# A change to a kernel

A Trainium2 kernel in raw Bass. Each change is traced through the code before it is run; then its result is given, and at the end why.

## The inputs

From the reference program:

~~~python
D_MODEL = 2048
BATCH = 1
SEQ = 256
DEPTH = 2
HEAD_DIM = 128
MIX_WIDTH = 2048
Q_BLOCK = 128
ROPE_THETA = 10000.0
EPS = 1e-6
MASKED = -1e30
FORCED = 1e9
NSA_HEADS = 8
NSA_KV_GROUPS = 2
NSA_CMP_LEN = 32
NSA_CMP_STRIDE = 16
NSA_CMP_HIDDEN = 256
NSA_SEL_LEN = 64
NSA_SEL_TOPN = 16
NSA_WINDOW = 512
DIFF_HEADS = 4
DIFF_QK_DIM = 64
DIFF_V_DIM = 128
DSA_HEADS = 12
DSA_KV_HEADS = 4
IDX_HEADS = 16
IDX_DIM = 64
DSA_TOPK_MAX = 256
MEM_HEADS = 4
MEM_LEN = 256
EVEN_SPLITS = (
    NSA_HEADS * HEAD_DIM,
    6 * NSA_KV_GROUPS * HEAD_DIM,
    NSA_HEADS * 3,
    NSA_HEADS * HEAD_DIM,
    DIFF_HEADS * 2 * DIFF_QK_DIM,
    DIFF_HEADS * 2 * DIFF_QK_DIM,
    DIFF_HEADS * DIFF_V_DIM,
    DIFF_HEADS * DIFF_V_DIM,
    MEM_HEADS * HEAD_DIM,
    MEM_HEADS * HEAD_DIM,
)
EVEN_IN = sum(EVEN_SPLITS)
ODD_IN = sum(ODD_SPLITS)
N_MIXERS = 2
N_ATTN_LAYERS = (DEPTH + N_MIXERS - 1) // N_MIXERS
N_RNN_LAYERS = DEPTH // N_MIXERS
GRID_W = 64
N_KV_HEADS = 4
CONV_W = 4
def setup_inputs(seed=0):
    out = dict(first_inputs(seed))
    for name, value in second_inputs(seed + 1).items():
        if name != "x":
            out[name + "_2"] = value
    return out
def setup_inputs(seed=0):
    import zlib
    import numpy as np
    out = dict(_drawn_inputs(seed))
    spreads = {}
    factors = {'mem_norm_gain': 8.0,
     'mem_qk_gain': 8.0,
     'nsa_qk_gain': 8.0,
     'diff_qk_gain': 4.472,
     'diff_lambda': 5.586,
     'diff_subln_gain': 4.977,
     'dsa_qk_gain': 8.0,
     'norm_mix_2': 3.554,
     'norm_ffn_2': 2.804,
     'attn_q_gain_2': 8.0,
     'attn_k_gain_2': 8.0,
     'rnn_b_a_2': 49.386,
     'rnn_b_i_2': 36.29,
     'rnn_conv_b_2': 3.407}
    for name, (base, spread) in spreads.items():
        noise = np.random.default_rng([zlib.crc32(name.encode()), seed]).standard_normal(out[name].shape)
        drawn = base * np.exp(spread * noise) if base else spread * noise
        out[name] = __import__('jax').numpy.asarray(drawn.astype(out[name].dtype))
    for name, factor in factors.items():
        out[name] = (out[name] * factor).astype(out[name].dtype)
    return out
~~~

## The kernel

This version passes the check below. Parts that the changes do not touch are left out, as marked.

~~~python
import math
from contextlib import ExitStack
import numpy as np
import concourse.bass as bass
import concourse.mybir as mybir
F32 = mybir.dt.float32
F32R = mybir.dt.float32r
BF16 = mybir.dt.bfloat16
ACT = mybir.ActivationFunctionType
ALU = mybir.AluOpType
AX = mybir.AxisListType.X
P = 128
T = 256
# ... lines 14 to 18 left out
DH = 128
NSA_H, NSA_G = 8, 2
NSA_R = NSA_H // NSA_G
DIFF_H, DIFF_D = 4, 64
# ... lines 23 to 26 left out
GQA_H, GQA_G = 16, 4
CMP_LEN, CMP_STRIDE, CMP_HID = 32, 16, 256
NCMP = (T - CMP_LEN) // CMP_STRIDE + 1
D_FF = 5632
FT = D_FF // P
CHUNK = 512
RAW = 4
# ... lines 34 to 38 left out
EVEN = dict(q=0, kc=1024, vc=1280, ks=1536, vs=1792, kw=2048, vw=2304, g=2560, z=2584,
            bq=3608, bk=4120, bv=4632, bz=5144, mq=5656, mz=6168)
# ... lines 41 to 54 left out
LAMBDA_INIT = 0.8 - 0.6 * math.exp(-0.3 * 0)
# ... lines 56 to 79 left out
    for half, tag in ((64, "128"), (32, "64")):
        put("cos" + tag, np.cos(angles(tok, half)))
        put("sin" + tag, np.sin(angles(tok, half)))
    last = np.zeros((64,), np.int64)
# ... lines 84 to 94 left out
class Signal:
    def __init__(self, ctx, nc, name, step=1):
        self.sem = ctx.enter_context(nc.semaphore(name))
        self.base = 0
        self.step = step
    def at(self, n):
        return (self.base + n) * self.step
    def advance(self, n):
        self.base += n
    def mark(self):
        return Mark(self.sem, self.base, self.step)
class Mark:
    def __init__(self, sem, base, step):
        self.sem, self.base, self.step = sem, base, step
    def at(self, n):
        return (self.base + n) * self.step
class Chain:
    def __init__(self, ctx, nc, name):
        self.sem = ctx.enter_context(nc.semaphore(name))
# ... lines 114 to 120 left out
def build(nc, i, out):
    ctx = ExitStack()
    with ctx:
# ... lines 124 to 128 left out
        def take(name, shape, dt=F32, offset=None):
# ... lines 130 to 157 left out
        e.CB, _ = take("causal_bf16", [P, P], BF16)
        e.IB, _ = take("ident_bf16", [P, P], BF16)
        e.NB, nb_off = take("topk_bias_bf16", [P, MT, T], BF16)
        e.LAM, _ = take("lambda", [P, 8])
# ... lines 162 to 184 left out
        e.turned = lambda q: e.PR[:, q % 2, (2048, 3608)[q // 2]:(2048, 3608)[q // 2] + 4 * T]
        e.PS = ctx.enter_context(nc.psum_tensor("psum", [P, 8, 512], F32))
# ... lines 187 to 198 left out
        e.s_hroot = Signal(ctx, nc, "s_hroot")
        e.s_hnorm = Signal(ctx, nc, "s_hnorm")
        e.s_roped = Signal(ctx, nc, "s_roped")
        e.s_turned = Signal(ctx, nc, "s_turned")
        e.s_quarterturned = Signal(ctx, nc, "s_quarterturned")
# ... lines 204 to 209 stand in the diff
        e.s_inverse = Signal(ctx, nc, "s_inverse")
        e.s_factor = Signal(ctx, nc, "s_factor")
        e.s_pturned = Signal(ctx, nc, "s_pturned")
        e.s_pcopied = Signal(ctx, nc, "s_pcopied")
        e.s_pv = Signal(ctx, nc, "s_pv")
# ... lines 215 to 226 left out
        e.s_first = Signal(ctx, nc, "s_first")
# ... lines 228 to 291 left out
        e.v_chain, e.a_chain, e.p_chain = (Chain(ctx, nc, f"s_{n}_chain") for n in ("vector", "scalar", "pool"))
# ... lines 293 to 297 left out
        flow.add(Gemm, evac="kv", prep=Summed(e, GC_MEM, [e.s_early] + [e.s_memt[b // 2] for b in range(1, 8)], STREAM), beside=Constants(e))
        even = Even(e)
        flow.add(Gemm, evac="proj", prep=Given(e, e.X[:], GC_NORM, e.s_x, [e.s_xt[b // 2] for b in range(8)], GIVEN_LEAD), post=even.heads, beside=even)
        flow.add(Gemm, evac="resid", prep=LateGated(e, even, [(EVEN["q"], EVEN["z"], 1024), (EVEN["bq"], EVEN["bz"], 512),
                                                              (EVEN["mq"], EVEN["mz"], 512)], MIXED_LEAD))
        odd = Odd(e)
        flow.add(Gemm, evac="proj", prep=Norm(e, e.X[:], GC_NORM + KT, lead=CHUNK_LEAD, quarters=(0, 1, 2)), post=odd.heads, beside=odd)
        flow.add(Gemm, evac="resid", prep=LateGated(e, odd, [(ODD["q"], ODD["z"], 1536), (ODD["mq"], ODD["mz"], 512)]))
        gqa = Gqa(e)
        flow.add(Gemm, evac="proj", prep=Norm(e, e.X[:], GC_MIX, lead=CHUNK_LEAD, quarters=(0, 1, 2)), post=gqa.heads, beside=gqa)
        proj = flow.stages[-1]
        flow.add(Gemm, evac="resid", prep=GqaTurn(e, gqa, proj), beside=GqaLate(gqa, proj.granules), order=LATE_QUARTER)
        flow.add(FfnUp, prep=Norm(e, e.X[:], GC_FFN, lead=CHUNK_LEAD, quarters=(0, 1, 2)))
        flow.add(FfnDown)
        rnn = Recurrent(e)
        flow.add(Gemm, evac="xy", prep=Norm(e, e.X[:], GC_MIX + KT, lead=HALF_LEAD), beside=rnn)
        flow.add(Gemm, evac="resid", prep=RnnTurn(e, rnn))
        flow.add(FfnUp, prep=Norm(e, e.X[:], GC_FFN + KT, lead=CHUNK_LEAD, quarters=(0, 1, 2)))
# ... lines 316 to 322 left out
        return dict(first=CHUNK, view=lambda c, q: v[:, q, :, bass.ds(c * CHUNK, CHUNK)])
    def chunked(w, chunks):
        v = w.rearrange("(q k p) n -> p q k n", p=P, k=4)
        return dict(first=chunks[0][1], chunks=chunks, view=lambda c, q: v[:, q, :, chunks[c][0]:chunks[c][0] + chunks[c][1]])
# ... lines 327 to 344 left out
def load(e, sp, g, dst, src, k=None):
    slot = k
# ... lines 347 to 349 left out
    sp.dma_start(dst, src).then_inc(e.s_load[slot].sem, 16)
# ... lines 351 to 357 left out
def arrived(e, eng, slot, rounds):
    eng.wait_ge(e.s_load[slot].sem, e.s_load[slot].at(rounds))
# ... lines 360 to 400 left out
class Stage:
# ... lines 402 to 413 left out
    def split_hi(self, act, j, slot, rounds, n=GRAN):
        e = self.e
        if not self.opening(j):
            act.wait_ge(self.load[slot].sem, self.load[slot].at(rounds))
        for b in range(2):
            if self.opening(j):
                self.prep.turn_hi(act, 0, (b,))
                if b == 0:
                    act.wait_ge(e.s_opening.sem, e.s_opening.at(1))
                    e.nc.scalar.activation(e.WH[0][:, 0:n // 4], e.RAW[0][:, 0:n // 4], ACT.Copy).then_inc(e.s_openhi.sem, 1)
                    act.wait_ge(e.s_opening_next.sem, e.s_opening_next.at(1))
                    e.nc.scalar.activation(e.WH[0][:, n // 4:n // 2], e.RAW[0][:, n // 4:n // 2], ACT.Copy).then_inc(self.hi.sem, 1)
# ... lines 426 to 430 left out
            e.nc.scalar.activation(e.WH[(2 * slot + b) % HL][:, 0:n // 2], e.RAW[slot][:, b * n // 2:(b + 1) * n // 2],
                                   ACT.Copy).then_inc(self.hi.sem, 1)
    def split_lo(self, dve, j, slot, n=GRAN, between=None):
# ... lines 434 to 458 left out
class Gemm(Stage):
    def __init__(self, e, prev, evac, prep=None, post=None, beside=None, order=()):
# ... lines 461 to 467 left out
        self.kind, self.post, self.last = evac, post, n - 1
# ... lines 469 to 474 left out
        self.evac = e.s_evac.mark()
# ... lines 476 to 483 left out
        at = 2 * ((self.first_bank + c) % 2)
# ... lines 485 to 489 left out
    def sync(self, sp):
        e = self.e
        for j, (c, q) in enumerate(self.order):
# ... lines 493 to 497 left out
            if self.opening(j):
                dst = e.RAW[0][:].rearrange("p (k n) -> p k n", n=w)
                for k, part in enumerate((e.s_opening, e.s_opening_next)):
                    sp.dma_start(dst[:, k:k + 1], self.view(c, q)[:, k:k + 1]).then_inc(part.sem, 16)
                self.prev.second(sp)
                sp.dma_start(dst[:, 2:4], self.view(c, q)[:, 2:4]).then_inc(e.s_load[0].sem, 16)
            elif not self.fetched(j):
                load(e, sp, self.g0 + j, e.RAW[j % 4][:, 0:4 * w].rearrange("p (k n) -> p k n", n=w), self.view(c, q), j % 4)
    def evacuate(self, eng, c):
# ... lines 507 to 509 left out
        if self.kind in ("proj", "xy", "kv"):
            if self.kind == "kv":
                dst = e.KV[:, c // 2][:, :, c % 2 * CHUNK:c % 2 * CHUNK + w]
            elif self.kind == "xy":
                dst = self.beside.tokens(c)
            else:
                dst = e.PR[:, :, x0:x0 + w]
# ... lines 517 to 584 left out
        for part in (self.prep, self.beside, self.post):
# ... lines 586 to 625 left out
class First(Stage):
# ... lines 627 to 631 left out
    def before_load(self, sp, j):
        e, i = self.e, self.e.i
        if j == 0:
            sp.dma_start(e.turned(0)[:, 0:2 * T], i["mem_turned"][:, 0:2 * T]).then_inc(e.s_early.sem, 16)
        if 0 < j < 4:
            sp.dma_start(e.turned(j), i["mem_turned"][:, 4 * j * T:4 * (j + 1) * T]).then_inc(e.s_memt[j].sem, 16)
        if j == 6:
            sp.dma_start(e.CT[:, P:CT_N], i["consts"][:, P:CT_N]).then_inc(e.s_const.sem, 16)
        if 8 <= j < 12:
# ... lines 641 to 645 left out
            sp.dma_start(e.turned(q), i["x_turned"][:, 4 * q * T:4 * (q + 1) * T]).then_inc(e.s_xt[q].sem, 16)
# ... lines 647 to 650 left out
    def second(self, sp):
        e = self.e
        sp.dma_start(e.turned(0)[:, 2 * T:4 * T], e.i["mem_turned"][:, 2 * T:4 * T]).then_inc(e.s_memt[0].sem, 16)
# ... lines 654 to 668 left out
class Constants:
# ... lines 670 to 685 left out
    def pool(self, pool):
# ... lines 687 to 691 left out
        for at, src in self.row_loads:
            pool.dma_start(e.G[:, at:at + src.shape[1]], src.to_broadcast([P, src.shape[1]])).then_inc(e.s_rows.sem, 16)
# ... lines 694 to 697 left out
    def scalar(self, act, s):
# ... lines 699 to 701 left out
        if s == self.LAMBDA:
            act.wait_ge(e.s_setup.sem, e.s_setup.at(1))
            nc.scalar.activation(e.LAM[:, 2:4], e.LAM[:, 0:2], ACT.Exp).then_inc(e.s_setup.sem, 1)
    def vector(self, dve, s):
        e, nc, ch = self.e, self.e.nc, self.e.v_chain
        if s == self.COPY:
# ... lines 708 to 711 left out
            ch(dve, nc.vector.tensor_copy(e.CB[:], e.CT[:, CT["causal"]:CT["causal"] + P]))
            ch(dve, nc.vector.tensor_copy(e.IB[:], e.CT[:, 0:P]))
            for at, n, f in ((GROW["mem"], DH, DH ** -0.5), (GROW["mem"] + 2 * DH, DH, DH ** -0.5),
                             (GROW["nsa"], DH, DH ** -0.5), (GROW["diff"], DIFF_D, DIFF_D ** -0.5),
                             (GROW["dsa"], DH, DH ** -0.5), (GROW["aq"], DH, DH ** -0.5),
                             (GROW["subln"], DH, 1.0 - LAMBDA_INIT)):
                ch(dve, nc.vector.tensor_scalar(e.G[:, at:at + n], e.G[:, at:at + n], float(f), None, ALU.mult))
            lam = e.G[:, GROW["lam"]:GROW["lam"] + 256].rearrange("p (a b d) -> p a b d", a=2, b=2)
            ch(dve, nc.vector.tensor_tensor(e.STAT[:, 0:128].rearrange("p (a d) -> p a d", a=2), lam[:, :, 0, :], lam[:, :, 1, :], ALU.mult))
            nc.vector.tensor_reduce(e.LAM[:, 0:2], e.STAT[:, 0:128].rearrange("p (a d) -> p a d", a=2), AX, ALU.add).then_inc(e.s_setup.sem, 1)
# ... lines 722 to 729 stand in the diff
        self.out, self.evac = e.s_out.mark(), prev.evac
        e.s_out.advance(4)
    def sync(self, sp):
        e = self.e
        dst = e.out[0].rearrange("(m p) d -> p m d", p=P)
        for part, (m, lo, hi) in enumerate(((slice(0, MT), 0, 2), (slice(0, 1), 2, 4), (slice(1, 2), 2, 3), (slice(1, 2), 3, 4))):
            cols = slice(lo * CHUNK, hi * CHUNK)
            sp.wait_ge(self.evac.sem, self.evac.at(part + 1))
            sp.dma_start(dst[:, m, cols], e.X[:, m, cols]).then_inc(self.out.sem, 16)
# ... lines 739 to 747 left out
        self.banks, self.mid_tensor, self.before = banks, mid_tensor, before
# ... lines 749 to 758 left out
class Turn:
# ... lines 760 to 763 left out
        self.turned, self.ahi, self.alo = e.s_turned.mark(), e.s_ahi.mark(), e.s_alo.mark()
# ... lines 765 to 770 left out
    def turn(self, pe, q):
        e = self.e
        for k in range(4 * q, 4 * q + 4):
            self.ready(pe, k)
            b = k // 2
            before = [x for x in range(b) if self.banks[x] == self.banks[b]]
            if k % 2 == 0 and before and before[-1] // 2 not in self.quarters:
                pe.wait_ge(self.alo.sem, self.alo.at(before[-1] + 1))
# ... lines 779 to 781 left out
            if k % 2:
                last.then_inc(self.turned.sem, 1)
# ... lines 784 to 790 left out
        if self.lead is not None and q in self.lead.mid_tensor:
            self.turn(pe, self.lead.mid_tensor[q])
    def after_tensor(self, pe, q):
        if self.lead is not None and q in self.lead.late_tensor:
# ... lines 795 to 802 left out
        if self.lead is not None and q in self.lead.late_halves:
# ... lines 804 to 811 left out
        if self.lead is not None and q in self.lead.late_halves:
# ... lines 813 to 827 left out
    def source(self, eng, b):
        eng.wait_ge(self.turned.sem, self.turned.at(b + 1 - 2 * len(self.quarters)))
# ... lines 830 to 859 left out
class Norm(Turn):
# ... lines 861 to 868 left out
    def source(self, eng, b):
        q = b // 2
        if q in self.quarters:
            eng.wait_ge(self.qturned.sem, self.qturned.at(self.quarters.index(q) + 1))
# ... lines 873 to 877 left out
    def blocks(self, dve, j):
        e = self.e
        for q, first, count in self.quarters and BLOCK_SLOTS[self.slots].get(j, ()):
            if first == 0:
                dve.wait_ge(*self.final[q])
            for n in range(first, first + count):
                rows, cols = divmod(n, 4)
                src = self.src[32 * rows:32 * rows + 32, :, q * CHUNK:(q + 1) * CHUNK].rearrange("p m (k x c) -> p m k x c", k=4, x=4)[:, :, :, cols, :]
                dst = e.XB[32 * cols:32 * cols + 32, 4 * q:4 * q + 4, :].rearrange("p k (m x t) -> p m k x t", m=MT, x=4)[:, :, :, rows, :]
# ... lines 887 to 909 left out
    def after_lo(self, dve, q):
        super().after_lo(dve, q)
        e = self.e
        if q == 3:
# ... lines 914 to 916 left out
            e.nc.vector.reciprocal(e.RS[:], self.rt).then_inc(self.scaled.sem, 1)
# ... lines 918 to 933 left out
class Summed(Given):
# ... lines 935 to 956 left out
    def sum_lo(self, dve, j):
# ... lines 958 to 962 left out
        if j == self.MEAN:
# ... lines 964 to 966 left out
            e.nc.vector.reciprocal(e.RS[:], self.rt).then_inc(self.scaled.sem, 1)
# ... lines 968 to 978 left out
        tiles = [val + t * P for val, gate, w in parts for t in range(w // P)]
# ... lines 980 to 984 left out
        self.evac, self.chunks = prev.evac, prev.chunks
# ... lines 986 to 998 left out
def heads(view, at, n, w=DH):
    return view[:, :, at:at + n * w].rearrange("p m (h d) -> p m h d", h=n)
class Heads:
# ... lines 1002 to 1004 left out
        self.evac, self.square, self.hsquare, self.hmean, self.hroot, self.hnorm = (
            s.mark() for s in (e.s_evac, e.s_square, e.s_hsquare, e.s_hmean, e.s_hroot, e.s_hnorm))
        self.chunks = [[] for _ in chunks]
        of = lambda x: [c for c, (x0, w) in enumerate(chunks) if x0 <= x < x0 + w][0]
        for col, count, w, gain, rot in groups:
# ... lines 1010 to 1038 left out
        out, at = [], c0
# ... lines 1040 to 1053 left out
        at = 64 + (job["index"] % 5 * 3 + kind) * 16
        return self.e.STAT[:, at:at + n]
    def scalar(self, act, c, q):
        e = self.e
        jobs = self.of(c)
        if q == 1 and jobs:
            act.wait_ge(self.evac.sem, self.evac.at(c + 1))
            if jobs[0]["index"]:
                act.wait_ge(self.hmean.sem, self.hmean.at(jobs[0]["index"]))
# ... lines 1063 to 1068 left out
        if q == 2:
            for job in jobs:
                act.wait_ge(self.hmean.sem, self.hmean.at(job["index"] + 1))
                e.nc.scalar.activation(self.stat(job, 1), self.stat(job, 0), ACT.Sqrt).then_inc(self.hroot.sem, 1)
    def vector(self, dve, c, q):
        e = self.e
        ch = e.v_chain
        for job in self.of(c):
            h, w = job["v"].shape[2:]
            if q == 1:
                dve.wait_ge(self.hsquare.sem, self.hsquare.at(job["index"] + 1))
# ... lines 1080 to 1082 left out
            if q == 2:
                dve.wait_ge(self.hroot.sem, self.hroot.at(job["index"] + 1))
# ... lines 1085 to 1094 left out
    def pool(self, pool):
        e = self.e
        ch = e.p_chain
        mult = lambda out, a, b: e.nc.gpsimd.tensor_tensor(out, a, b, ALU.mult)
        for n, job in enumerate(self.jobs):
# ... lines 1100 to 1105 left out
            else:
                pool.wait_ge(self.hnorm.sem, self.hnorm.at(job["index"] + 1))
# ... lines 1108 to 1124 left out
            elif job["rot"] is not None:
                if job["gain"] is not None:
                    ch(pool, last)
                cos, sin, pairs = job["rot"]
                half = w // (2 * pairs)
# ... lines 1130 to 1171 left out
def tab(e, name, pairs, a, half, h):
    t = e.CT[:, CT[name]:CT[name] + MT * pairs * half].rearrange("p (m a d) -> p m a d", m=MT, a=pairs)[:, :, a, :]
    return t.unsqueeze(2).to_broadcast([P, MT, h, half])
class Pairs:
    TURN, VALUES, STATS = 1, 2, 304
    def __init__(self, e, turns, pairs, E, PT):
        self.e, self.turns, self.pairs, self.E, self.PT = e, turns, pairs, E, PT
        self.at = {p["slot"]: n for n, p in enumerate(pairs)}
        self.order = sorted(turns)
        self.hturned, self.hcopied, self.score, self.negmax, self.exp, self.clamped, self.inverse, self.factor, self.pturned, self.pcopied, \
# ... lines 1182 to 1192 stand in the diff
    def final(self, slot):
        return self.stored.sem, self.stored.at(1 + max(n for s, n in self.at.items() if s <= slot))
    def turned(self, x):
        k = max(k for k, s in enumerate(self.order) if x in self.turns[s]["cols"])
        return self.hcopied.sem, self.hcopied.at(k + 1)
# ... lines 1198 to 1203 stand in the diff
        return self.e.PS[:, 5, :].rearrange("p (i k) -> p i k", i=2)[:, :, 0:self.pairs[n]["keys"]]
    def O(self, n):
        return self.e.PS[:, 6, 0:T].rearrange("p (i d) -> p i d", i=2)
# ... lines 1207 to 1217 stand in the diff
    def sync(self, sp, s):
        pass
    def pool(self, pool):
        pass
    def tensor(self, pe, s):
        e, nc = self.e, self.e.nc
        if s in self.turns:
            t, k = self.turns[s], self.order.index(s)
# ... lines 1226 to 1233 left out
            last.then_inc(self.hturned.sem, 1)
        if s in self.at:
            n = self.at[s]
            p = self.pairs[n]
            for ready in p["scores"]:
# ... lines 1239 to 1250 stand in the diff
            pe.wait_ge(self.pcopied.sem, self.pcopied.at(n + 1))
            if n:
# ... lines 1253 to 1273 stand in the diff
            n = self.at[s - 2]
            act.wait_ge(self.negmax.sem, self.negmax.at(n + 1))
            if n:
                act.wait_ge(self.pturned.sem, self.pturned.at(n))
            for i in range(2):
                nc.scalar.activation(self.E[:, i, 0:self.pairs[n]["keys"]], self.S(n)[:, i, :], ACT.Exp, bias=self.col(0, n)[:, i:i + 1],
                                     accum_out=self.col(1, n)[:, i:i + 1]).then_inc(self.exp.sem, 1)
        if s - 2 - self.TURN in self.at:
            n = self.at[s - 2 - self.TURN]
            act.wait_ge(self.pturned.sem, self.pturned.at(n + 1))
            self.copy(act, n)
        if s - 2 in self.turns:
            t, k = self.turns[s - 2], self.order.index(s - 2)
# ... lines 1287 to 1290 left out
    def between(self, dve, s):
        nc = self.e.nc
        if s - 2 in self.at:
            n = self.at[s - 2]
            if self.VALUES and n >= 4:
                dve.wait_ge(self.stored.sem, self.stored.at(n - 3))
            self.maxima(dve, n)
        if self.VALUES and s - 2 - self.VALUES in self.at:
            n = self.at[s - 2 - self.VALUES]
            p = self.pairs[n]
            dve.wait_ge(self.pv.sem, self.pv.at(n + 1))
            if n in self.factors:
                dve.wait_ge(self.factor.sem, self.factor.at(self.factors.index(n) + 1))
                r = self.col(4, n)
# ... lines 1305 to 1314 stand in the diff
                ins = nc.vector.scalar_tensor_tensor(p["dst"], self.O(n)[:, 1, :], r[:, 1:2], p["dst"], ALU.mult, ALU.add)
            else:
                ins = nc.vector.tensor_tensor(p["dst"], self.O(n), r.unsqueeze(2).to_broadcast([P, 2, DH]), ALU.mult)
# ... lines 1318 to 1332 stand in the diff
    QUADS, GROUPS = 4, CMP_LEN // 4
    FOLD, SECOND = (14, 22), (15, 23)
    STATS_AT = 368
    def __init__(self, e):
        c, pr, kv = EVEN, e.PR, e.KV[:, 0]
        self.e, self.heads = e, even_heads(e)
        evac = e.s_evac.mark()
        self.evac = evac
        head = lambda x, m: pr[:, m, x:x + DH]
        keys = lambda view, x: view[:, :, x:x + DH]
        turn = lambda view, x, ready, cols=None: dict(view=view[:, :, x:x + 2 * P], heads=2, ready=ready, cols=range(x, x + 2 * P) if cols is None else cols)
        ready = self.heads.final
        self.raw, self.blocks, self.prepared, self.group, self.parts, self.fold, self.hidden, self.second, self.ksquare, self.kmean, \
# ... lines 1346 to 1351 left out
        turns = {8: turn(kv, 0, [ready(None)], ()), 9: turn(kv, 256, [ready(None)], (None,)),
                 12: turn(pr, 0, [ready(0)]), 13: turn(pr, 256, [ready(0)]), 16: turn(pr, 512, [ready(512)]), 17: turn(pr, 768, [ready(512)]),
                 20: turn(pr, c["ks"], [ready(c["ks"])]), 23: turn(pr, c["kw"], [ready(c["kw"])]),
                 32: turn(pr, c["bq"], [ready(c["bq"])]), 33: turn(pr, c["bq"] + 256, [ready(c["bq"])]),
                 36: turn(pr, c["bk"], [ready(c["bk"])]), 37: turn(pr, c["bk"] + 256, [ready(c["bk"])]),
                 44: turn(pr, c["mq"], [ready(c["mq"]), (self.added.sem, self.added.at(2))]), 45: turn(pr, c["mq"] + 256, [ready(c["mq"])])}
        self.order, self.turns, self.hcopied = sorted(turns), turns, e.s_hcopied.mark()
        pairs = []
        for h in range(NSA_H):
            g = h // NSA_R * DH
            for m in range(MT):
                pairs.append(dict(slot=self.ATTEND + 2 * h + m, keys=(m + 1) * P, q=[head(h * DH, m)] * 2,
                                  k=[keys(pr, c[x] + g)[:, 0:m + 1, :] for x in ("ks", "kw")], v=[keys(pr, c[x] + g) for x in ("vs", "vw")],
# ... lines 1365 to 1380 stand in the diff
                              mask=None, scores=[self.turned(x), self.turned(None)], values=[], dst=keys(pr, x), sum=None, factor=None))
        buffers = pr[:, :, c["kc"]:c["kc"] + 512].rearrange("p j (i k) -> p j i k", i=2)
        super().__init__(e, turns, pairs, buffers[:, 0], buffers[:, 1])
        late = EVEN_CHUNKS[10][0]
        self.weights = [pr[:, :, x:x + 512] for x in (c["bz"], c["mz"], c["mq"], late + 312)]
        self.BLOCKS = pr[:, :, c["bq"]:c["bq"] + 1024].rearrange("p j (l x) -> p j l x", l=CMP_LEN)
        self.PARTS = pr[:, 0, c["bv"]:c["bv"] + 512].rearrange("p (j n) -> p j n", j=2)
        self.HIDT = pr[:, 1, c["bv"]:c["bv"] + 256].rearrange("p (j i g c) -> p j i g c", j=2, i=2, g=NSA_G)
        self.KC, self.SQ = (pr[0:64, 1, c["bv"] + x:c["bv"] + x + DH] for x in (256, 384))
# ... lines 1390 to 1410 left out
        two = s - self.COMPRESS - 4
# ... lines 1412 to 1419 left out
    def tensor(self, pe, s):
# ... lines 1421 to 1431 left out
        two = s - self.COMPRESS
# ... lines 1433 to 1448 left out
        if s in self.SECOND:
# ... lines 1450 to 1454 left out
            last.then_inc(self.second.sem, 1)
# ... lines 1456 to 1458 left out
        if s == self.CHOSEN:
            pe.wait_ge(self.compressed.sem, self.compressed.at(1))
            pe.wait_ge(*self.turned(768))
# ... lines 1462 to 1468 left out
        if s == self.PROBS:
            pe.wait_ge(self.cprob.sem, self.cprob.at(1))
            pe.wait_ge(*self.turned(EVEN["kw"]))
# ... lines 1472 to 1475 left out
        if s in self.ADDED:
# ... lines 1477 to 1479 left out
            if k >= 2:
                pe.wait_ge(*self.turned(EVEN["mq"] + 256))
# ... lines 1482 to 1489 left out
    def scalar(self, act, s):
# ... lines 1491 to 1494 left out
        if s - 1 in self.FOLD:
            j = self.FOLD.index(s - 1)
            act.wait_ge(self.group.sem, self.group.at((j + 1) * self.GROUPS))
            nc.scalar.activation(self.PARTS[:, j, :], e.PS[:, 6 - j, 0:CMP_HID], ACT.Copy).then_inc(self.parts.sem, 1)
# ... lines 1499 to 1504 left out
        if s == self.SECOND[0] + 2:
            act.wait_ge(self.second.sem, self.second.at(1))
# ... lines 1507 to 1514 left out
        if s == self.PROBS + 2:
            act.wait_ge(self.cturned.sem, self.cturned.at(1))
            for m in range(MT):
                nc.scalar.activation(self.ECT(m), e.PS[0:64, 6 + m, :], ACT.Copy).then_inc(self.ccopied.sem, 1)
        n = MT * DIFF_H
        if s == self.SUBLAYER:
            act.wait_ge(*super().final(self.DIFF + 7))
# ... lines 1522 to 1527 left out
        at = self.STATS_AT + (2 * k + m) * 8
        return self.e.STAT[:, at:at + 8]
    def vector(self, dve, s):
# ... lines 1531 to 1572 left out
        if s == self.SECOND[1] + 2:
            dve.wait_ge(self.second.sem, self.second.at(2))
            nc.vector.tensor_copy(e.VC[:], e.PS[0:64, 4, 128:128 + DH]).then_inc(self.compressed.sem, 1)
        shape = [P, NSA_R, NSA_G, NCMP]
# ... lines 1577 to 1622 left out
class Odd(Pairs):
    UNITS = {9: (0, 3), 10: (1, 3), 12: (0, 0), 13: (1, 0), 17: (0, 1), 18: (1, 1), 19: (0, 2), 20: (1, 2)}
    TWICE, SELECT, ATTEND, MEMORY = 9, 23, 31, 43
    def __init__(self, e):
        c, pr, kv = ODD, e.PR, e.KV[:, 1]
        self.e, self.heads = e, odd_heads(e)
        evac = e.s_evac.mark()
        head = lambda x, m: pr[:, m, x:x + DH]
        keys = lambda view, x: view[:, :, x:x + DH]
# ... lines 1632 to 1634 left out
        self.copied, self.index, self.relu, self.accumulated, self.biased = (
            s.mark() for s in (e.s_twice, e.s_index, e.s_relu, e.s_accumulated, e.s_biased))
# ... lines 1637 to 1646 left out
        values = [(evac.sem, evac.at(8))]
        pairs = []
        for h in range(0, DSA_H, 2):
            for m in range(MT):
                n = (m + 1) * P
                pairs.append(dict(slot=self.ATTEND + h + m, keys=n, q=[head(x * DH, m) for x in (h, h + 1)],
                                  k=[keys(pr, c["k"] + x // 3 * DH)[:, 0:m + 1, :] for x in (h, h + 1)],
                                  v=[keys(pr, c["v"] + x // 3 * DH) for x in (h, h + 1)], mask=(e.NB[:, m, 0:n], 0),
                                  scores=[self.turned(h * DH), self.turned(c["k"] + (h + 1) // 3 * DH), (self.biased.sem, self.biased.at(1))], values=values,
                                  dst=pr[:, m, h * DH:(h + 2) * DH].rearrange("p (i d) -> p i d", i=2), sum=None, factor=None))
        for h in range(MEM_H):
            x = c["mq"] + h * DH
            pairs.append(dict(slot=self.MEMORY + h, keys=T, q=[head(x, m) for m in range(MT)], k=[keys(kv, h * DH)] * 2, v=[keys(kv, 512 + h * DH)] * 2,
                              mask=None, scores=[self.turned(x), self.turned(None)], values=[], dst=keys(pr, x), sum=None, factor=None))
# ... lines 1661 to 1667 left out
        self.evac = evac
# ... lines 1669 to 1677 left out
    def tensor(self, pe, s):
        e, nc = self.e, self.e.nc
        super().tensor(pe, s)
        if s in self.UNITS:
# ... lines 1682 to 1684 left out
            pe.wait_ge(*self.turned(iq))
            pe.wait_ge(*self.turned(ik))
            if u:
                pe.wait_ge(self.relu.sem, self.relu.at(u))
            for a in range(2):
                for b in range(2):
                    rows = slice(64 * b, 64 * b + 64)
# ... lines 1692 to 1742 left out
        both = lambda step: ch(dve, [step(m) for m in range(MT)][-1])
# ... lines 1744 to 1755 left out
class Gqa(Pairs):
    SCORES, TURN, VALUES = 12, 1, None
    LATE = {26: 12, 27: 13, 28: 14, 29: 15}
    HALVES = {29: 6, 31: 7}
    def __init__(self, e):
        pr = e.PR
        self.e, self.heads = e, gqa_heads(e)
        k0, v0 = GQA_H * DH, (GQA_H + GQA_G) * DH
# ... lines 1764 to 1770 left out
        keys = lambda x: pr[:, :, x:x + DH]
        pairs = []
        for h in range(GQA_H):
            k = k0 + h // (GQA_H // GQA_G) * DH
            pairs.append(dict(slot=self.SCORES + h, keys=T, q=[pr[:, m, h * DH:(h + 1) * DH] for m in range(MT)], k=[keys(k)] * 2, mask=None,
                              scores=[self.turned(h * DH), self.turned(k0), self.turned(k0 + 256)], sum=None, factor=None))
# ... lines 1777 to 1779 left out
        self.evac, self.normed, self.tables = e.s_evac.mark(), e.s_normed.mark(), e.s_tables.mark()
# ... lines 1781 to 1787 left out
        at = kt * T + i * P
# ... lines 1789 to 1795 left out
    def values(self, pe, h, bank):
# ... lines 1797 to 1821 left out
class GqaTurn(Turn):
# ... lines 1823 to 1838 left out
    def half(self, pe, h):
# ... lines 1840 to 1844 left out
        last = self.gqa.values(pe, h, self.banks[b])
# ... lines 1846 to 1896 left out
class FfnUp(Stage):
# ... lines 1898 to 1920 left out
    def scalar(self, act):
        e = self.e
        def body(f):
            first = isinstance(f, int)
# ... lines 1925 to 1953 left out
    def turn(self, dve, f, first, count):
# ... lines 1955 to 1957 left out
        for n in range(first, first + count):
            rows, cols = divmod(n, 4)
            src = e.HID[32 * rows:32 * rows + 32, :, :].rearrange("p m (k x c) -> p m k x c", k=4, x=4)[:, :, :, cols, :]
            dst = e.HT[32 * cols:32 * cols + 32, 4 * f:4 * f + 4, :].rearrange("p k (m x t) -> p m k x t", m=MT, x=4)[:, :, :, rows, :]
# ... lines 1962 to 1968 left out
    def vector(self, dve):
        for f in range(self.n):
            for g in range(8):
                slot = 2 * (g - 2)
# ... lines 1973 to 1984 left out
    def tensor(self, pe):
        e, prep = self.e, self.prep
        def products(f, part):
            first = isinstance(f, int) and f == 0
# ... lines 1989 to 2014 left out
class FfnDown(Stage):
# ... lines 2016 to 2019 left out
        self.evac = e.s_evac.mark()
        self.part = e.s_part.mark()
# ... lines 2022 to 2029 left out
        at = KT - 4 if isinstance(j, int) and j == self.n - 1 else 0
# ... lines 2031 to 2109 left out
    def products(self, kk, h, m, hh, hl, q, s, at, first=False, final=False, part=None):
# ... lines 2111 to 2119 left out
    def tensor(self, pe):
        up = self.prev
        final = self.n - 1
        def body(j):
            hh, hl = self.tiles(j)
            for q in range(4):
                first = isinstance(j, int) and j == 0 and q == 0
# ... lines 2127 to 2144 left out
        at = lambda h, k: (2 * (2 + h) + k) % HL
# ... lines 2146 to 2161 left out
class Recurrent:
# ... lines 2163 to 2267 left out
    def vector(self, dve, s):
# ... lines 2269 to 2276 left out
        if k is not None:
            for b in range(2):
                n = 2 * k + b
                dve.wait_ge(self.centre.sem, self.centre.at(n + 1))
                for tap, shift in ((0, 2), (1, 1), (3, -1)):
                    for j in range(2):
                        at = 2 * n + j
                        dst = e.XC[:, at, max(shift, 0):T + min(shift, 0)]
# ... lines 2285 to 2348 left out
        self.evac = prev.evac
# ... lines 2350 to 2416 left out
COLUMNS = ["norm_gain", "mem_norm_gain", "norm_mix_2", "norm_ffn_2", "rnn_conv_w_2", "rnn_conv_b_2", "rnn_b_a_2", "rnn_b_i_2",
           "rnn_lambda_2", "nsa_cmp_pos"]
def columns(inputs):
    rows = [np.asarray(inputs[name]).reshape(-1, P) for name in COLUMNS] + [np.ones((1, P), np.float32)]
    return np.ascontiguousarray(np.concatenate(rows).T)
def turned(a):
    return np.ascontiguousarray(np.asarray(a)[0].reshape(T, KT, P).transpose(2, 1, 0).reshape(P, KT * T))
# ... lines 2424 to 2437 left out
~~~

## The check

Each version is built for the chip and then run in the instruction-level simulator with its race detector on. The run must end, and the outputs must be finite and agree with the reference within bounds. A version can fail by a data race, a semaphore race, a deadlock, NaN or inf, wrong values, a read of memory that it has not written, or a refusal by the build. The simulator fills memory that was never written with NaN and refuses most reads of bytes that still belong to an earlier tile.

## Change 1, to the kernel above

~~~diff
--- before.py
+++ after.py
@@ -204,6 +204,8 @@
         e.s_ahi = Signal(ctx, nc, "s_ahi")
         e.s_alo = Signal(ctx, nc, "s_alo")
         e.s_score = Signal(ctx, nc, "s_score")
+        e.s_mixed = Signal(ctx, nc, "s_mixed")
+        e.s_halfscore = Signal(ctx, nc, "s_halfscore")
         e.s_negmax = Signal(ctx, nc, "s_negmax")
         e.s_exp = Signal(ctx, nc, "s_exp")
         e.s_clamped = Signal(ctx, nc, "s_clamped")
@@ -722,8 +724,8 @@
         if s == self.LAMBDA:
             dve.wait_ge(e.s_setup.sem, e.s_setup.at(2))
             ch(dve, nc.vector.tensor_tensor(e.LAM[:, 4:5], e.LAM[:, 3:4], e.LAM[:, 2:3], ALU.subtract))
-            for i in (6, 7):
-                nc.vector.tensor_scalar(e.LAM[:, i:i + 1], e.LAM[:, 4:5], -LAMBDA_INIT, None, ALU.add)
+            nc.vector.memset(e.LAM[:, 6:7], 1.0)
+            nc.vector.tensor_scalar(e.LAM[:, 7:8], e.LAM[:, 4:5], -LAMBDA_INIT, None, ALU.add)
 class Store(Stage):
     def __init__(self, e, prev):
         super().__init__(e, prev, 0)
@@ -1182,11 +1184,13 @@
             self.pv, self.first, self.stored = (s.mark() for s in (e.s_hturned, e.s_hcopied, e.s_score, e.s_negmax, e.s_exp, e.s_clamped, e.s_inverse,
                                                                    e.s_factor, e.s_pturned, e.s_pcopied, e.s_pv, e.s_first, e.s_stored))
         self.factors = [n for n, p in enumerate(pairs) if p["factor"] is not None]
+        self.blends, self.mixed = [n for n, p in enumerate(pairs) if p["sum"] == "mixed"], e.s_mixed.mark()
+        self.half = e.s_halfscore.mark()
         self.sums = [n for n, p in enumerate(pairs) if p["sum"] == "pair"]
     def end(self):
         e, n = self.e, len(self.pairs)
         for s, k in ((e.s_hturned, len(self.turns)), (e.s_hcopied, len(self.turns)), (e.s_exp, 2 * n), (e.s_factor, len(self.factors)),
-                     (e.s_first, len(self.sums))):
+                     (e.s_first, len(self.sums)), (e.s_mixed, len(self.blends)), (e.s_halfscore, len(self.blends))):
             s.advance(k)
         for s in (e.s_score, e.s_negmax, e.s_clamped, e.s_inverse, e.s_pturned, e.s_pcopied, e.s_pv, e.s_stored):
             s.advance(n)
@@ -1198,6 +1202,8 @@
     def col(self, kind, n):
         at = self.STATS + (n % 4 * 5 + kind) * 2
         return self.e.STAT[:, at:at + 2]
+    def sides(self, n):
+        return 1 if n in self.blends else 2
     def S(self, n):
         return self.e.PS[:, 4, :].rearrange("p (i k) -> p i k", i=2)[:, :, 0:self.pairs[n]["keys"]]
     def TP(self, n):
@@ -1207,11 +1213,14 @@
     def flipped(self, n, i, kt):
         return self.TP(n)[:, i, kt * P:(kt + 1) * P]
     def ready(self, n):
+        if n in self.blends:
+            return self.mixed.sem, self.mixed.at(self.blends.index(n) + 1)
         return self.exp.sem, self.exp.at(2 * n + 2)
     def copy(self, act, n):
         if n:
             act.wait_ge(self.pv.sem, self.pv.at(n))
-        self.e.nc.scalar.activation(self.PT[:, :, 0:self.pairs[n]["keys"]], self.TP(n), ACT.Copy).then_inc(self.pcopied.sem, 1)
+        i = slice(0, self.sides(n))
+        self.e.nc.scalar.activation(self.PT[:, i, 0:self.pairs[n]["keys"]], self.TP(n)[:, i], ACT.Copy).then_inc(self.pcopied.sem, 1)
     def maxima(self, dve, n):
         dve.wait_ge(self.score.sem, self.score.at(n + 1))
         self.e.nc.vector.tensor_reduce(self.col(0, n), self.S(n), AX, ALU.max, negate=True).then_inc(self.negmax.sem, 1)
@@ -1239,12 +1248,12 @@
                 pe.wait_ge(*ready)
             if n:
                 pe.wait_ge(self.exp.sem, self.exp.at(2 * n))
-            for i in range(2):
-                last = nc.tensor.matmul(self.S(n)[:, i, :].rearrange("p (m k) -> p m k", k=P), p["q"][i], p["k"][i], start=True, stop=True)
-                if p["mask"] is not None:
-                    bias, k0 = p["mask"]
-                    last = nc.tensor.matmul(self.S(n)[:, i, k0:k0 + bias.shape[-1]], e.IB[:], bias, start=False, stop=True, skip_group_check=True)
-            last.then_inc(self.score.sem, 1)
+            if n in self.blends:
+                self.scores(pe, n, 0).then_inc(self.half.sem, 1)
+            else:
+                for i in range(2):
+                    last = self.scores(pe, n, i)
+                last.then_inc(self.score.sem, 1)
         if self.VALUES and s - self.VALUES in self.at:
             n = self.at[s - self.VALUES]
             p = self.pairs[n]
@@ -1253,21 +1262,32 @@
                 pe.wait_ge(self.stored.sem, self.stored.at(n))
             for ready in p["values"]:
                 pe.wait_ge(*ready)
-            for i in range(2):
+            for i in range(self.sides(n)):
                 for kt in range(p["keys"] // P):
                     last = nc.tensor.matmul(self.O(n)[:, i, :], self.PT[:, i, kt * P:(kt + 1) * P], p["v"][i][:, kt, :], start=(kt == 0),
                                             stop=(kt == p["keys"] // P - 1))
             last.then_inc(self.pv.sem, 1)
+        if s in self.at and self.at[s] in self.blends:
+            n = self.at[s]
+            pe.wait_ge(self.half.sem, self.half.at(self.blends.index(n) + 1))
+            self.scores(pe, n, 1).then_inc(self.score.sem, 1)
         if s - self.TURN in self.at:
             n = self.at[s - self.TURN]
             pe.wait_ge(*self.ready(n))
             if n:
                 pe.wait_ge(self.pcopied.sem, self.pcopied.at(n))
-            for i in range(2):
+            for i in range(self.sides(n)):
                 for kt in range(self.pairs[n]["keys"] // P):
                     at = slice(kt * P, (kt + 1) * P)
                     last = nc.tensor.transpose(self.flipped(n, i, kt), self.E[:, i, at], e.CT[:, 0:P])
             last.then_inc(self.pturned.sem, 1)
+    def scores(self, pe, n, i):
+        e, p = self.e, self.pairs[n]
+        last = e.nc.tensor.matmul(self.S(n)[:, i, :].rearrange("p (m k) -> p m k", k=P), p["q"][i], p["k"][i], start=True, stop=True)
+        if p["mask"] is not None:
+            bias, k0 = p["mask"]
+            last = e.nc.tensor.matmul(self.S(n)[:, i, k0:k0 + bias.shape[-1]], e.IB[:], bias, start=False, stop=True, skip_group_check=True)
+        return last
     def scalar(self, act, s):
         e, nc = self.e, self.e.nc
         if s - 2 in self.at:
@@ -1305,10 +1325,8 @@
             else:
                 dve.wait_ge(self.inverse.sem, self.inverse.at(n + 1))
                 r = self.col(3, n)
-            if p["sum"] == "before":
-                dve.wait_ge(self.stored.sem, self.stored.at(n))
-                for i in range(2):
-                    ins = nc.vector.scalar_tensor_tensor(p["dst"][:, i, :], self.O(n)[:, i, :], r[:, i:i + 1], p["dst"][:, i, :], ALU.mult, ALU.add)
+            if p["sum"] == "mixed":
+                ins = nc.vector.tensor_copy(p["dst"], self.O(n)[:, 0, :])
             elif p["sum"] == "pair":
                 nc.vector.tensor_scalar(p["dst"], self.O(n)[:, 0, :], r[:, 0:1], None, ALU.mult).then_inc(self.first.sem, 1)
                 dve.wait_ge(self.first.sem, self.first.at(self.sums.index(n) + 1))
@@ -1318,15 +1336,24 @@
             ins.then_inc(self.stored.sem, 1)
     def vector(self, dve, s):
         e, nc = self.e, self.e.nc
-        if s - 2 - self.TURN in self.at:
-            n = self.at[s - 2 - self.TURN]
-            dve.wait_ge(self.exp.sem, self.exp.at(2 * n + 2))
-            nc.vector.tensor_scalar(self.col(2, n), self.col(1, n), 1e-30, None, ALU.max).then_inc(self.clamped.sem, 1)
-            dve.wait_ge(self.clamped.sem, self.clamped.at(n + 1))
-            nc.vector.reciprocal(self.col(3, n), self.col(2, n)).then_inc(self.inverse.sem, 1)
-            if n in self.factors:
-                dve.wait_ge(self.inverse.sem, self.inverse.at(n + 1))
-                nc.vector.tensor_tensor(self.col(4, n), self.col(3, n), self.pairs[n]["factor"], ALU.mult).then_inc(self.factor.sem, 1)
+        if s - 2 - self.TURN in self.at and self.at[s - 2 - self.TURN] not in self.blends:
+            self.sums_inverted(dve, self.at[s - 2 - self.TURN])
+        if s - 2 in self.at and self.at[s - 2] in self.blends:
+            n = self.at[s - 2]
+            self.sums_inverted(dve, n)
+            dve.wait_ge(self.factor.sem, self.factor.at(self.factors.index(n) + 1))
+            first, second = (self.E[:, i, 0:self.pairs[n]["keys"]] for i in range(2))
+            e.v_chain(dve, nc.vector.tensor_scalar(first, first, self.col(4, n)[:, 0:1], None, ALU.mult))
+            nc.vector.scalar_tensor_tensor(first, second, self.col(4, n)[:, 1:2], first, ALU.mult, ALU.add).then_inc(self.mixed.sem, 1)
+    def sums_inverted(self, dve, n):
+        nc = self.e.nc
+        dve.wait_ge(self.exp.sem, self.exp.at(2 * n + 2))
+        nc.vector.tensor_scalar(self.col(2, n), self.col(1, n), 1e-30, None, ALU.max).then_inc(self.clamped.sem, 1)
+        dve.wait_ge(self.clamped.sem, self.clamped.at(n + 1))
+        nc.vector.reciprocal(self.col(3, n), self.col(2, n)).then_inc(self.inverse.sem, 1)
+        if n in self.factors:
+            dve.wait_ge(self.inverse.sem, self.inverse.at(n + 1))
+            nc.vector.tensor_tensor(self.col(4, n), self.col(3, n), self.pairs[n]["factor"], ALU.mult).then_inc(self.factor.sem, 1)
 class Even(Pairs):
     COMPRESS, CHOSEN, PROBS, ATTEND, DIFF, MEMORY, SUBLAYER = 6, 18, 25, 24, 40, 48, 52
     ADDED = {42: (0, 0), 43: (1, 0), 46: (0, 1), 47: (1, 1)}
@@ -1365,16 +1392,14 @@
                                   mask=(e.CB[:], m * P), scores=[self.turned(h * DH), self.turned(c["kw"]), (self.compressed.sem, self.compressed.at(2))],
                                   values=[(evac.sem, evac.at(6)), (self.ccopied.sem, self.ccopied.at(2))], dst=head(h * DH, m), sum="pair",
                                   factor=pr[:, m, c["g"] + 3 * h + 1:c["g"] + 3 * h + 3]))
-        for h in range(0, DIFF_H, 2):
-            q, k, v = ([c[x] + (h + i) * DH for i in range(2)] for x in ("bq", "bk", "bv"))
+        halves = [slice(part * DIFF_D, (part + 1) * DIFF_D) for part in range(2)]
+        for h in range(DIFF_H):
+            q, k, v = (c[x] + h * DH for x in ("bq", "bk", "bv"))
             for m in range(MT):
-                for part in range(2):
-                    rows = slice(part * DIFF_D, (part + 1) * DIFF_D)
-                    pairs.append(dict(slot=self.DIFF + 2 * h + 2 * m + part, keys=(m + 1) * P, q=[pr[rows, m, x:x + DH] for x in q],
-                                      k=[pr[rows, 0:m + 1, x:x + DH] for x in k], v=[keys(pr, x) for x in v], mask=(e.CB[:], m * P),
-                                      scores=[self.turned(q[0]), self.turned(k[0])], values=[(evac.sem, evac.at(9))],
-                                      dst=pr[:, m, q[0]:q[0] + 2 * DH].rearrange("p (i d) -> p i d", i=2), sum="before" if part else None,
-                                      factor=e.LAM[:, 6:8] if part else None))
+                pairs.append(dict(slot=self.DIFF + 2 * h + m, keys=(m + 1) * P, q=[pr[rows, m, q:q + DH] for rows in halves],
+                                  k=[pr[rows, 0:m + 1, k:k + DH] for rows in halves], v=[keys(pr, v)], mask=(e.CB[:], m * P),
+                                  scores=[self.turned(q), self.turned(k)], values=[(evac.sem, evac.at(9))],
+                                  dst=pr[:, m, q:q + DH], sum="mixed", factor=e.LAM[:, 6:8]))
         for h in range(MEM_H):
             x = c["mq"] + h * DH
             pairs.append(dict(slot=self.MEMORY + h, keys=T, q=[head(x, m) for m in range(MT)], k=[keys(kv, h * DH)] * 2, v=[keys(kv, 512 + h * DH)] * 2,
~~~

### Trace

1. The hunks in order.
   - Two new signals, `s_mixed` and `s_halfscore`.
   - `LAM[:, 6:7]` becomes 1.0; `LAM[:, 7:8]` keeps `LAM[4] - LAMBDA_INIT`.
   - `Pairs` gains `blends`, `mixed`, `half`; `end` advances both signals by `len(self.blends)`.
   - `sides(n)` is 1 for a blend, else 2.
   - `ready` gives `mixed` for a blend; `copy` handles only `sides(n)` sides of `PT` and `TP` (bank 5).
   - Scores of a blend (bank 4) are issued in two parts, with value products (bank 6) between them.
   - Value products and transposes run `sides(n)` times.
   - `between` stores a blend by a plain copy from `O(n)[:, 0, :]`.
   - `vector` inverts a blend's sums one step earlier and mixes `E` in place.
   - `Even` makes one pair per differential head and token block, with `q`/`k` on partitions 0-63 and 64-127.

2. The arithmetic. `LAM[2:4]` are exponentials, and `LAM[4] = LAM[3] - LAM[2]`, so column 7 is `LAM[3] - LAM[2] - LAMBDA_INIT`, the negated lambda. Formerly the second part of each head was added with factor minus lambda over its sum. Now `col(4)` is `[1/s0, -lambda/s1]`, and `E0*r0 + E1*r1` goes through one product with V. The value is algebraically the same, and both halves of a head share one V, so `v=[keys(pr, v)]` with `sides` 1 never indexes `v[1]`.

3. The memset and the following `tensor_scalar` carry no increment. Is `LAM[6:8]` readable when `col(4)` is formed? They write different columns, the subtract is chained ahead of them, and the reader is VectorE itself. The first read is for pair 16 at step 42, behind many chained and waited VectorE instructions. The old last write had no increment of its own either, but what matters is that those later waited completions stand between.

4. Slots and counts. NSA uses 24 + 2h + m, which is 24..39, n = 0..15. DIFF uses 40 + 2h + m: h=0 gives 40, 41; h=1 gives 42, 43; h=3 gives 46, 47, n = 16..23. MEMORY is 48..51, n = 24..27. Eight differential pairs stood here before too, so `final(self.DIFF + 7)` still means `stored.at(24)`. `factors` is now n = 0..23, and index and issue order agree. `end` derives its advances from those lists.

5. Is the transposed query ready? `self.turned(q)` for q = bq, bq+128 finds turn 32; for bq+256, bq+384 it finds turn 33. Keys find 36 and 37. Scalar copies of turn 37 are placed at step 39, ahead of slot 44. No lookup is empty.

6. Scores, n = 16, slot 40. TensorE waits `exp.at(32)`, so bank 4 is free of ACT reads of pair 15. `self.scores(pe, 16, 0)` issues the rows 0-63 product and its full-row mask product, incrementing `half` to 1. Value products of slot 38 follow. Then `pe.wait_ge(self.half.sem, self.half.at(1))` and the rows 64-127 product. Could the two row tiles collide in bank 4? The Trainium skill's PSUM page says different row tiles may not write one bank together and software must order them; the wait on completion of half 0 does that. The masks of each half use 128 rows directly behind a 64-row product, the sequence that each part had before, for both row halves.

7. Does the second `start=True` spoil half 0? It clears bits over the bank's quadrants, not data, and half 0's mask is already accumulated. Half 1's mask then finds its own bits set. `score` rises once per pair, on the last product of half 1, and `maxima` waits `score.at(17)`, covering both halves. The middle trip n = 19 and last n = 23 differ only in `half.at(4)` and `half.at(8)`.

8. VectorE order of the sums. At step 42, slot 39 (n = 15) is inverted first, then slot 40 (n = 16). At step 49, slot 46 is skipped and slot 47 (n = 23) done. At step 50, slot 47 is skipped as a blend and slot 48 is not one, so nothing happens. At step 51, slot 48 (n = 24). `clamped` therefore rises 16, 17, ... 24, 25, matching every `at(n + 1)`.

9. The mixing. `sums_inverted` waits `exp.at(2n + 2)`, both ACT writes of `E`. The scaling of `first` goes through `v_chain`, so the second instruction sees it. Both SBUF tensors start at partition 0, as does the scalar column. Output exactly equals an input's pattern in each, so no shifted overlap arises. The mix increments `mixed`, on which the transposes wait through `ready(n)`.

10. Reuse of `E`. `exp(n + 1)` waits `pturned.at(n + 1)`, raised after transposes that waited `mixed`; so ACT cannot overwrite either side under VectorE. `exp.at(2n+2)` is also still the release of bank 4 for the next scores.

11. Cycle? For slot x, PE step x+1 waits for `mixed` from VectorE step x+2. That waits for ACT step x+2, which needs `negmax` from VectorE `between` at x+2 and `pturned` from PE step x. PE step x needs `mixed` from VectorE step x+1. The chain descends. PE step x+1 already needed ACT step x+2 and thus VectorE's `between` there; only the remainder of that step is added. How split buffers are released is left out, so that remainder cannot be traced fully, but no printed line closes a loop.

12. Does half 1's wait block PE? Its increment belongs to an earlier instruction of the same queue, and the value products between them wait on `pcopied` and `stored` of older pairs: for slot 42, `pcopied` of slot 40 needs its transposes at PE step 41, already issued. `stored` of slot 39 belongs to VectorE step 43, whose `between` first runs `maxima` for slot 41, whose score was issued at PE step 41. No part needs half 1 of slot 42.

13. `PT`, `TP`, `O`. Blends write, copy and read side 0 only. `TP(n)[:, slice(0, 1)]` and `PT[:, slice(0, 1), 0:keys]` have equal shapes. Memory pair 24 writes both sides of `TP`, then both of `PT`, before reading either. Old waits `pcopied.at(n)`, `pv.at(n)` and `stored.at(n)` remain.

14. The store. `dst=pr[:, m, q:q + DH]` overlays that pair's own query block. `pv` implies both scores were consumed, and no other pair reads that head and block. The removed wait on `stored.at(n)` guarded a read of `dst`, which the plain copy no longer has. Statistics columns recur after four pairs; `between` waits `stored.at(n - 3)`.

15. Names: `scores`, `half`, `mixed` and `sides` clash with no printed attribute of a `Pairs` subclass. Other users have `sum` None or "pair", so `sides` is 2 and their order is unchanged.

16. Nothing found fails. The riskiest new access is the second score half in bank 4, closed by `pe.wait_ge(self.half.sem, self.half.at(self.blends.index(n) + 1))`; next is the in-place mix of `E`, closed by `ready` returning `mixed`. The forecast is a pass, with the remaining doubt in the tighter VectorE-to-TensorE dependency among unprinted waits.

Verdict before the run: it passes the check (chance of passing: 83 in 100).

### Result

The version passed the check. It also gave the right result on a Trainium2 chip.

## Why change 1 passed

A near version failed with a data race:

~~~text
PsumBankConflict: PSUM bank conflict (core 0): PE WRITE(psum) and the earlier PE WRITE(psum) both use PSUM bank 4, partitions 0-31, and nothing orders them: the earlier instruction is PE instruction #1690 and engine PE is only synchronized with PE instructions through #1665. PSUM collision: two Tensor Engine matmuls from different row tiles (stationary operands at SBUF partitions 0 and 64, tiling mode 64x128) write the same PSUM bank quadrant (partitions 0-127 and 0-127) without ordering. The PE array runs different row tiles of one tiling mode concurrently; on trn2 this is NRT error 1004 (PSUM_COLLISION) at 4 or more fp32 columns per matmul and silently wrong sums at 1-2 columns.
[cut]
~~~

From that version to this one (the hunks that bear on the fault; 2 others are left out):

~~~diff
--- before.py
+++ after.py
@@ -1248,13 +1250,9 @@
                 pe.wait_ge(self.exp.sem, self.exp.at(2 * n))
             if n in self.blends:
+                self.scores(pe, n, 0).then_inc(self.half.sem, 1)
+            else:
                 for i in range(2):
-                    nc.tensor.matmul(self.S(n)[:, i, :].rearrange("p (m k) -> p m k", k=P), p["q"][i], p["k"][i], start=True, stop=True)
-            for i in range(2):
-                if n not in self.blends:
-                    last = nc.tensor.matmul(self.S(n)[:, i, :].rearrange("p (m k) -> p m k", k=P), p["q"][i], p["k"][i], start=True, stop=True)
-                if p["mask"] is not None:
-                    bias, k0 = p["mask"]
-                    last = nc.tensor.matmul(self.S(n)[:, i, k0:k0 + bias.shape[-1]], e.IB[:], bias, start=False, stop=True, skip_group_check=True)
-            last.then_inc(self.score.sem, 1)
+                    last = self.scores(pe, n, i)
+                last.then_inc(self.score.sem, 1)
         if self.VALUES and s - self.VALUES in self.at:
             n = self.at[s - self.VALUES]
@@ -1270,4 +1268,8 @@
                                             stop=(kt == p["keys"] // P - 1))
             last.then_inc(self.pv.sem, 1)
+        if s in self.at and self.at[s] in self.blends:
+            n = self.at[s]
+            pe.wait_ge(self.half.sem, self.half.at(self.blends.index(n) + 1))
+            self.scores(pe, n, 1).then_inc(self.score.sem, 1)
         if s - self.TURN in self.at:
             n = self.at[s - self.TURN]
@@ -1280,4 +1282,11 @@
                     last = nc.tensor.transpose(self.flipped(n, i, kt), self.E[:, i, at], e.CT[:, 0:P])
             last.then_inc(self.pturned.sem, 1)
+    def scores(self, pe, n, i):
+        e, p = self.e, self.pairs[n]
+        last = e.nc.tensor.matmul(self.S(n)[:, i, :].rearrange("p (m k) -> p m k", k=P), p["q"][i], p["k"][i], start=True, stop=True)
+        if p["mask"] is not None:
+            bias, k0 = p["mask"]
+            last = e.nc.tensor.matmul(self.S(n)[:, i, k0:k0 + bias.shape[-1]], e.IB[:], bias, start=False, stop=True, skip_group_check=True)
+        return last
     def scalar(self, act, s):
         e, nc = self.e, self.e.nc
~~~

The change puts both halves of a differential head into one pair, so `S(n)` in bank 4 is written by two products whose operands come from `halves`: SBUF partitions 0-63 and 64-127. These are different row tiles. The skill's PSUM page says different row tiles may not write one bank at the same time and that software must order them.

The line that keeps it right is `pe.wait_ge(self.half.sem, self.half.at(self.blends.index(n) + 1))`. The increment sits on the last instruction of `self.scores(pe, n, 0)`, so that half has completed before `self.scores(pe, n, 1)` starts.

The near version issued both products back to back in `for i in range(2):` under `if n in self.blends:`, with both masks after them and no wait. Its message names just that: two TensorE writes in bank 4, stationary operands "at SBUF partitions 0 and 64, tiling mode 64x128", with PE synchronised only through #1665 while the earlier write is #1690. Taking these for the two halves of one blend's scores is an inference from bank and partitions, but the differing lines shown hold no other such pair.

Before the change, each differential pair used one `rows` slice for both its products, so these two products never mixed row tiles; consecutive pairs were separated by `pe.wait_ge(self.exp.sem, self.exp.at(2 * n))`.

The trace in hindsight. The forecast was right. Step 6 decided it: it asked whether the row tiles meet in bank 4 and closed that with the wait on `half`.

Step 12 holds: `stored` of slot 39 is VectorE step 43, and `maxima` there serves slot 41, so nothing before the wait needs half 1 of slot 42.



Recounted: slots 40 to 47 are n = 16 to 23, `half` reaches 8, `clamped` rises in pair order. Step 11 left the release of split buffers untraced because those lines are left out; the run's completion settles that doubt about a cycle. Step 5's scalar copy placement and step 15's names likewise rested on partly unprinted code.

To carry over. When a change makes two matmuls of one tiling mode with stationary operands at different start partitions write the same PSUM bank quadrant, check for a wait on the first one's completion or an explicit drain before the second; TensorE queue order is not enough across row tiles of one tiling mode.
